# A change to a kernel

A Trainium2 kernel in Tile. Each change is traced through the code before it is run; then its result is given, and at the end why.

## The inputs

From the reference program:

~~~python
D_MODEL = 1024
BATCH = 1
SEQ = 512
DEPTH = 1
CHUNK = 64
RET_HEADS = 4
RET_QK_DIM = 256
RET_V_DIM = 256
RET_QK = RET_HEADS * RET_QK_DIM
RET_V = RET_HEADS * RET_V_DIM
POOL_WINDOWS = (2, 4, 8, 16)
POOL_GROUPS = 4
POOL_GROUP_DIM = 256
POOL_WIDTH = POOL_GROUPS * POOL_GROUP_DIM
N_BRANCH = 2
IN_WIDTH = 2 * RET_QK + 2 * RET_V + POOL_WIDTH + N_BRANCH * D_MODEL
D_FF = 2816
ROPE_BASE = 10000.0
NORM_EPS = 1e-6
FFN_RES_WEIGHT = 0.5
D_MIX = D_MODEL
D_CONV = D_MIX // 2
CONV_GROUPS = 8
CONV_GROUP_DIM = D_CONV // CONV_GROUPS
CONV_WIDTH = 3
GDN_HEADS = 4
GDN_HEAD_DIM = (D_MIX - D_CONV) // GDN_HEADS
GDN_WIDTH = GDN_HEADS * GDN_HEAD_DIM
GDN_CONV_WIDTH = 4
GDN_CHUNK = 64
D_IN_PROJ = 3 * D_CONV + 4 * GDN_WIDTH + 2 * GDN_HEADS
_drawn_inputs = setup_inputs
def setup_inputs(seed=0):
    out = dict(first_inputs(seed))
    for name, value in second_inputs(seed + 1).items():
        if name != "x":
            out[name + "_2"] = value
    return out
def setup_inputs(seed=0):
    import zlib
    import numpy as np
    out = dict(_drawn_inputs(seed))
    spreads = {}
    factors = {'norm_ffn1': 3.792,
     'norm_mix': 2.679,
     'gate_bias': 8.0,
     'pool_scale': 4.948,
     'norm_ffn2': 5.662,
     'gdn_dt_bias_2': 64.0,
     'gdn_out_norm_2': 3.844,
     'ffn2_norm_2': 3.477,
     'gdn_A_log_2': 8.0}
    for name, (base, spread) in spreads.items():
        noise = np.random.default_rng([zlib.crc32(name.encode()), seed]).standard_normal(out[name].shape)
        drawn = base * np.exp(spread * noise) if base else spread * noise
        out[name] = __import__('jax').numpy.asarray(drawn.astype(out[name].dtype))
    for name, factor in factors.items():
        out[name] = (out[name] * factor).astype(out[name].dtype)
    return out
~~~

## The kernel

This version passes the check below. Parts that the changes do not touch are left out, as marked.

~~~python
import math
from contextlib import ExitStack
import numpy as np
import concourse.bass as bass
import concourse.tile as tile
from concourse import mybir
from concourse._compat import with_exitstack
F32 = mybir.dt.float32
F32R = mybir.dt.float32r
I32 = mybir.dt.int32
AF = mybir.ActivationFunctionType
ALU = mybir.AluOpType
P = 128
T = 512
NT = T // P
D = 1024
KD = D // P
DFF = 2816
KF = DFF // P
EPS = 1e-6
SM = 1
RH = 4
GH = 4
CH = 64
NCH = T // CH
WINDOWS = (2, 4, 8, 16)
MAGIC = float(0x5F3759DF)
VEC_COLS = {}
# ... lines 29 to 37 left out
NVEC = _n
CONST_COLS = {}
# ... lines 40 to 46 left out
NCONST = _n
NKEEP = CONST_COLS["csum"][0]
def shape_constants():
    c = np.zeros((P, NCONST), np.float32)
    def put(name, a):
        o, w = CONST_COLS[name]
        c[: a.shape[0], o : o + w] = a.reshape(a.shape[0], w)
# ... lines 54 to 76 left out
    half = 128
# ... lines 78 to 87 left out
class Kern:
    def __init__(self, ctx, tc):
        self.ctx, self.tc, self.nc = ctx, tc, tc.nc
        self.n = 0
    def nm(self, s):
        self.n += 1
        return f"{s}_{self.n}"
    def pool(self, ctx, name, psum=False):
        kw = dict(space=bass.MemoryType.PSUM) if psum else {}
        return ctx.enter_context(self.tc.tile_pool(name=name, bufs=1, reuse_waits="tile", **kw))
@with_exitstack
def tile_blocks(ctx: ExitStack, tc: tile.TileContext, ins, out, stop=None):
    nc = tc.nc
    K = Kern(ctx, tc)
    nm = K.nm
    const = K.pool(ctx, "const")
# ... lines 104 to 108 left out
    vec = const.tile([P, NVEC], F32, name="vec")
    cst = const.tile([P, NKEEP], F32, name="cst")
    ones1 = const.tile([P, 1], F32, name="ones1")
    gcomb = const.tile([P, 8], F32, name="gcomb")
    def vcol(name, i=0, n=1):
        o = VEC_COLS[name][0] + i
        return vec[:, o : o + n]
    def cst_(name):
        o, w = CONST_COLS[name]
        return cst[:, o : o + w]
    h = [hp.tile([P, T], F32, name=f"h{k}") for k in range(KD)]
# ... lines 120 to 126 left out
    ident = cst_("ident")
    def tmp(cols=T, dtype=F32, rows=P):
        return tp.tile([rows, cols], dtype, name=nm("t"), tag="t", bufs=8)
    def split(dst_pool, tag, bufs, src, shape=None, scale=None):
        shape = shape or [P, T]
        hi = dst_pool.tile(shape, F32R, name=nm("hi"), tag=tag, bufs=bufs)
        lo = dst_pool.tile(shape, F32R, name=nm("lo"), tag=tag, bufs=bufs)
        split_into(hi, lo, src, scale)
        return hi, lo
    def split_into(hi, lo, src, scale=None):
        if scale is None:
            nc.scalar.activation(hi, src, AF.Copy)
            nc.vector.tensor_tensor(lo, src, hi.bitcast(F32), ALU.subtract)
        else:
            nc.scalar.activation(hi, src, AF.Copy, scale=scale)
            nc.vector.scalar_tensor_tensor(lo, src, scale, hi.bitcast(F32), ALU.mult, ALU.subtract)
    def weights(src, nk, m):
        raw = wp.tile([P, nk, m], F32, name=nm("wr"), tag="wr", bufs=3)
        nc.sync.dma_start(raw, src)
        wh = wp.tile([P, nk, m], F32R, name=nm("wh"), tag="wh", bufs=3)
        wl = wp.tile([P, nk, m], F32R, name=nm("wl"), tag="wl", bufs=3)
        split_into(wh, wl, raw)
        return wh, wl
    def mm3(ps, lh, ll, rh, rl, start, stop):
        nc.tensor.matmul(ps, lh, rh, start=start, stop=False)
        nc.tensor.matmul(ps, lh, rl, start=False, stop=False)
        nc.tensor.matmul(ps, ll, rh, start=False, stop=stop)
    def proj(psp, src, xs, tag="mm", bufs=5):
        wh, wl = weights(src, len(xs), P)
        ps = psp.tile([P, T], F32, name=nm("ps"), tag=tag, bufs=bufs)
        for k, (xh, xl) in enumerate(xs):
            mm3(ps, wh[:, k, :], wl[:, k, :], xh, xl, k == 0, k == len(xs) - 1)
        return ps
    def rsqrt_cols(src, n, scale):
        v = rp.tile([P, n], F32, name=nm("rv"), tag="rv", bufs=4)
        nc.vector.tensor_scalar(v, src, scale, EPS, ALU.mult, ALU.add)
        return newton(v, n)
    def newton(v, n):
        y = rp.tile([P, n], I32, name=nm("ry"), tag="ry", bufs=4)
        nc.vector.tensor_scalar(y, v.bitcast(I32), 1, None, ALU.logical_shift_right)
        nc.vector.tensor_scalar(y, y, -1.0, MAGIC, ALU.mult, ALU.add)
        a = rp.tile([P, n], F32, name=nm("ra"), tag="ra", bufs=4)
        b = rp.tile([P, n], F32, name=nm("rb"), tag="rb", bufs=12)
        yf = y.bitcast(F32)
        for it in range(3):
            nc.vector.tensor_tensor(a, yf, yf, ALU.mult)
            nc.vector.scalar_tensor_tensor(a, a, -0.5, v, ALU.mult, ALU.mult)
            nc.vector.scalar_tensor_tensor(b, a, 1.5, yf, ALU.add, ALU.mult)
            yf = b
        return b
    def spread(psp, cols, groups=1):
        ps = psp.tile([P, T], F32, name=nm("pb"), tag="sm", bufs=SM)
        m = P // groups
        for t in range(NT):
            for g in range(groups):
                nc.tensor.matmul(ps[g * m : (g + 1) * m, t * P : (t + 1) * P],
                                 cols[:, t, g : g + 1].to_broadcast([P, m]), ident, start=True, stop=True)
        return ps
    def col_sums(psp, sqs, n=1, rhs=None):
        rhs = ones1 if rhs is None else rhs
        ps = psp.tile([P, NT, n], F32, name=nm("pc"), tag="sm", bufs=SM)
        for t in range(NT):
            for j, s in enumerate(sqs):
                nc.tensor.matmul(ps[:, t, :], s[:, t * P : (t + 1) * P], rhs,
                                 start=(j == 0), stop=(j == len(sqs) - 1))
        return ps
    def col1(cols):
        return cols.rearrange("p (t o) -> p t o", o=1)
    class Prep:
        def __init__(self, gain, gain2=None, split=True):
            self.gain, self.gain2, self.split = gain, gain2, split
            self.xs = []
            self.acc = rp.tile([P, T], F32, name=nm("acc"), tag="acc", bufs=2)
            self.acc2 = rp.tile([P, T], F32, name=nm("acc"), tag="acc", bufs=2) if gain2 is not None else None
# ... lines 201 to 213 left out
        def scales(self, psp):
            cols = rsqrt_cols(col_sums(psp, [self.acc]).rearrange("p t o -> p (t o)"), NT, 1.0 / D)
            if self.acc2 is not None:
                ps = col_sums(psp, [self.acc2]).rearrange("p t o -> p (t o)")
                v = rp.tile([P, NT], F32, name=nm("rv"), tag="rv", bufs=4)
                nc.vector.tensor_tensor(v, ps, cols, ALU.mult)
                nc.vector.tensor_tensor(v, v, cols, ALU.mult)
                nc.vector.tensor_scalar(v, v, 1.0 / D, EPS, ALU.mult, ALU.add)
                c2 = newton(v, NT)
                nc.vector.tensor_tensor(c2, c2, cols, ALU.mult)
                return cols, [self.spread(psp, c) for c in (cols, c2)]
            return cols, self.spread(psp, cols)
        def spread(self, psp, cols):
            rb = rp.tile([P, T], F32, name=nm("rb"), tag="rbig", bufs=2)
            nc.scalar.activation(rb, spread(psp, col1(cols)), AF.Copy)
            return rb
    def ffn(xs, get_rb, w_in, w_out, nxt):
        with ExitStack() as c:
# ... lines 232 to 246 left out
            for d in range(KD):
                ps = psp.tile([P, T], F32, name=nm("ps"), tag="mm", bufs=6)
# ... lines 249 to 254 left out
    def mix1(prep, nxt):
        xs = prep.xs
        w = ins["w_in"]
        with ExitStack() as c:
            rt = K.pool(c, nm("ret"))
            rets = []
            with ExitStack() as c2:
# ... lines 262 to 264 left out
                cs = [atp.tile([P, T], F32, name=nm("cs")) for _ in range(2)]
# ... lines 266 to 270 left out
                for hd in range(RH):
                    dec = atp.tile([P, T], F32, name=nm("dec"), tag="dec", bufs=2)
# ... lines 273 to 287 left out
                    vh = atp.tile([P, NT, 256], F32R, name=nm("vh"), tag="v", bufs=4)
                    vl = atp.tile([P, NT, 256], F32R, name=nm("vl"), tag="v", bufs=4)
                    for t in range(NT):
                        pv = psp.tile([P, 256], F32, name=nm("pv"), tag="mm", bufs=3)
# ... lines 292 to 300 left out
                    ph = atp.tile([P, 1280], F32R, name=nm("ph"), tag="p", bufs=3)
                    pl = atp.tile([P, 1280], F32R, name=nm("pl"), tag="p", bufs=3)
                    for j in range(NT):
                        n = T - j * P
                        ps = psp.tile([P, T], F32, name=nm("psc"), tag="at", bufs=3)
# ... lines 306 to 314 left out
                    for e in range(2):
                        ps = psp.tile([P, T], F32, name=nm("pso"), tag="at", bufs=3)
# ... lines 317 to 340 left out
            with ExitStack() as c2:
                pp = K.pool(c2, nm("win"))
                PADC = 16
                for g, win in enumerate(WINDOWS):
# ... lines 345 to 348 left out
                    for e in range(2):
                        a = pp.tile([P, PADC + T], F32, name=nm("pa"), tag="pa", bufs=2)
# ... lines 351 to 354 left out
                        while s < win:
                            nxt_t = pp.tile([P, PADC + T], F32, name=nm("pw"), tag="pw", bufs=3)
# ... lines 357 to 366 left out
                    for dd in range(2):
                        ps = psp.tile([P, T], F32, name=nm("pm"), tag="mm", bufs=6)
# ... lines 369 to 393 left out
    def mix2(prep, nxt):
        xs = prep.xs
        w = ins["w_mix_in"]
        S = [P, NT, P]
        with ExitStack() as c:
            yp = K.pool(c, nm("yc"))
            yc, os_ = [], []
            with ExitStack() as c2:
# ... lines 402 to 404 left out
                rcol, rb = prep.scales(psp)
                gcst = cp.tile([P, NCONST - NKEEP], F32, name=nm("gcst"))
                nc.scalar.dma_start(gcst, ins["cst"][:, NKEEP:])
                def gc_(name, i=0):
                    o = CONST_COLS[name][0] - NKEEP + i * P
                    return gcst[:, o : o + P]
                def ct(n, dtype=F32):
                    return cp.tile([P, n], dtype, name=nm("c"), tag=f"c{n}", bufs=24)
                wbr = cp.tile([P, KD, 8], F32, name=nm("wbr"))
                nc.sync.dma_start(wbr, ins["w_ba"])
                wbh = cp.tile([P, KD, 8], F32R, name=nm("wbh"))
                wbl = cp.tile([P, KD, 8], F32R, name=nm("wbl"))
                split_into(wbh, wbl, wbr)
                ba = cp.tile([P, NT, 8], F32, name=nm("ba"))
                pba = psp.tile([P, NT, 8], F32, name=nm("pba"), tag="sm", bufs=SM)
                for t in range(NT):
                    sl = slice(t * P, (t + 1) * P)
                    for k in range(KD):
                        xh, xl = xs[k]
                        nc.tensor.matmul(pba[:, t, :], xh[:, sl], wbh[:, k, :], start=(k == 0), stop=False)
                        nc.tensor.matmul(pba[:, t, :], xh[:, sl], wbl[:, k, :], start=False, stop=False)
                        nc.tensor.matmul(pba[:, t, :], xl[:, sl], wbh[:, k, :], start=False, stop=(k == KD - 1))
                nc.vector.tensor_tensor(ba, pba, col1(rcol).to_broadcast([P, NT, 8]), ALU.mult)
                def th(x):
                    return x.rearrange("p (t q) -> p t q", q=4)
                def hb(x):
                    return x.rearrange("p (o q) -> p o q", o=1).to_broadcast([P, NT, 4])
# ... lines 432 to 452 left out
                pg = psp.tile([P, 16], F32, name=nm("pg"), tag="sm", bufs=SM)
                nc.tensor.matmul(pg, gc_("csum"), g, start=True, stop=True)
                nc.vector.tensor_copy(gc, pg)
                pg2 = psp.tile([P, 16], F32, name=nm("pg"), tag="sm", bufs=SM)
                nc.tensor.matmul(pg2, gc_("clast"), gc, start=True, stop=True)
# ... lines 458 to 461 left out
                def cb(a):
                    return a.rearrange("p (o c) -> p o c", o=1).to_broadcast(S)
                decs, gls = [], []
                for hd in range(GH):
                    pb = spread(psp, th(gc)[:, :, hd : hd + 1])
                    gl = ct(8)
                    nc.scalar.activation(gl, pb[:, CH - 1 :: CH], AF.Exp)
                    gls.append(gl)
                    dt_ = gp.tile(S, F32, name=nm("dec"), tag="dec", bufs=4)
                    for t in range(NT):
                        nc.vector.tensor_scalar(dt_[:, t, :], pb[:, t * P : (t + 1) * P],
                                                gc[:, 4 * t + hd : 4 * t + hd + 1], 0.0, ALU.subtract, ALU.min)
                    nc.vector.tensor_tensor(dt_, dt_, cb(gc_("negmask")), ALU.add)
                    nc.scalar.activation(dt_, dt_, AF.Exp)
                    decs.append(dt_)
                def conv(x_, names, i, kw):
                    nt = 12 if kw == 4 else 4
                    y = tmp()
                    nc.vector.tensor_scalar(y, x_, vcol(names, (kw - 1) * nt + i), None, ALU.mult)
                    for s in range(1, kw):
                        nc.vector.scalar_tensor_tensor(y[:, s:], x_[:, : T - s], vcol(names, (kw - 1 - s) * nt + i),
                                                       y[:, s:], ALU.mult, ALU.add)
                    return y
                def tile2(tag, bufs):
                    return gp.tile(S, F32, name=nm(tag), tag=tag, bufs=bufs)
                def flat(x):
                    return x.rearrange("p t c -> p (t c)")
                def bank():
                    return psp.tile(S, F32, name=nm("pg"), tag="g", bufs=3)
                def head(hd):
                    qkv = []
                    for s in range(3):
                        ps = proj(psp, w[12 + 4 * s + hd], xs, bufs=2)
                        x_ = tmp()
                        nc.vector.tensor_tensor(x_, ps, rb, ALU.mult)
                        y = conv(x_, "gdn_conv_w_2", 4 * s + hd, 4)
                        o = gp.tile([P, T], F32, name=nm("qkv"), tag="q" if s == 0 else "kv", bufs=2 if s == 0 else 3)
                        nc.scalar.activation(o, y, AF.Silu)
                        qkv.append(o)
                    q, k, v = qkv
                    sq, sk = tmp(), tmp()
                    nc.scalar.activation(sq, q, AF.Square)
                    nc.scalar.activation(sk, k, AF.Square)
                    rq = rsqrt_cols(col_sums(psp, [sq]).rearrange("p t o -> p (t o)"), NT, 1.0)
                    rk = rsqrt_cols(col_sums(psp, [sk]).rearrange("p t o -> p (t o)"), NT, 1.0)
                    bh, gch, egh, gdh = (th(x)[:, :, hd] for x in (beta, gc, eg, gd))
                    cols = cp.tile([P, NT, 3], F32, name=nm("c3"), tag="c3", bufs=2)
                    ckb, ckd = ct(4), ct(4)
                    nc.vector.tensor_scalar(cols[:, :, 0], rq, 1.0 / math.sqrt(P), None, ALU.mult)
                    nc.vector.tensor_tensor(cols[:, :, 1], rk, bh, ALU.mult)
                    nc.vector.tensor_tensor(cols[:, :, 2], cols[:, :, 0], egh, ALU.mult)
                    nc.vector.tensor_tensor(ckb, cols[:, :, 1], egh, ALU.mult)
                    nc.vector.tensor_tensor(ckd, rk, gdh, ALU.mult)
                    def tb(x):
                        return x.rearrange("p (t o) -> p t o", o=1).to_broadcast(S)
                    kb_, kd, vb = tile2("kb", 2), tile2("kd", 2), tile2("vb", 2)
                    pt = bank()
                    for t in range(NT):
                        nc.tensor.transpose(pt[:, t, :], k[:, t * P : (t + 1) * P], ident)
                    nc.vector.tensor_tensor(kb_, pt, tb(ckb), ALU.mult)
                    nc.vector.tensor_tensor(kd, pt, tb(ckd), ALU.mult)
                    pt = bank()
                    for t in range(NT):
                        nc.tensor.transpose(pt[:, t, :], v[:, t * P : (t + 1) * P], ident)
                    nc.vector.tensor_tensor(vb, pt, bh.rearrange("p (t o) -> p t o", o=1).to_broadcast(S), ALU.mult)
                    dk_ = tile2("dk", 1)
                    nc.vector.tensor_tensor(dk_, decs[hd], tb(rk), ALU.mult)
                    at, u_ = tile2("at", 2), tile2("u", 1)
                    for dst, rhs, qi in ((u_, k, 1), (at, q, 0)):
                        pgm = bank()
                        for t in range(NT):
                            sl = slice(t * P, (t + 1) * P)
                            nc.tensor.matmul(pgm[:, t, :], k[:, sl], rhs[:, sl], start=True, stop=True)
                        nc.vector.tensor_tensor(dst, pgm, dk_, ALU.mult)
                        pb = spread(psp, cols[:, :, qi : qi + 1])
                        nc.vector.tensor_tensor(flat(dst), flat(dst), pb, ALU.mult)
                    pb = spread(psp, cols[:, :, 2:3])
                    nc.vector.tensor_tensor(q, q, pb, ALU.mult)
                    lt = tile2("lt", 1)
# ... lines 541 to 544 left out
                    zu, zt = tile2("zu", 3), tile2("zt", 2)
                    nc.vector.tensor_tensor(zu, u_, cb(gc_("m0u")), ALU.mult)
                    nc.vector.tensor_tensor(zu, cb(ident), zu, ALU.subtract)
                    nc.vector.tensor_tensor(zt, lt, cb(gc_("ml")), ALU.mult)
                    nc.vector.tensor_tensor(zt, cb(ident), zt, ALU.subtract)
                    for lv in range(1, 6):
                        lk = tile2("lk", 2)
                        nc.gpsimd.tensor_tensor(lk, lt, cb(gc_("ml", lv)), ALU.mult)
# ... lines 553 to 557 left out
                        pz = bank()
                        for t in range(NT):
                            nc.tensor.matmul(pz[:, t, :], zt[:, t, :], y[:, t, :], start=True, stop=True)
                        if lv < 5:
# ... lines 562 to 564 left out
                            nc.vector.tensor_tensor(zt, zt, pz2, ALU.subtract)
                        nc.vector.tensor_tensor(zu, zu, pz, ALU.subtract)
                    pw = bank()
                    for t in range(NT):
                        nc.tensor.matmul(pw[:, t, :], kb_[:, t, :], zu[:, t, :], start=True, stop=True)
                    wt = tile2("wt", 2)
                    nc.scalar.activation(wt, pw, AF.Copy, scale=-1.0)
                    st = gp.tile([P, P], F32, name=nm("st"), tag="st", bufs=2)
                    nc.vector.memset(st, 0.0)
                    po = psp.tile([P, T], F32, name=nm("po"), tag="o", bufs=1)
                    for ci in range(NCH):
# ... lines 576 to 578 left out
                        if half == 0:
                            vn = gp.tile([P, P], F32, name=nm("vn"), tag="vn", bufs=3)
                            pss = psp.tile([P, 4, P], F32, name=nm("pss"), tag="s", bufs=1)
                        pv = pss[:, 2 * half, :]
                        nc.tensor.matmul(pv[r, :], zu[:, t, r], vb[:, t, :], start=True, stop=False)
                        nc.tensor.matmul(pv[r, :], wt[:, t, r], st, start=False, stop=True)
                        nc.scalar.activation(vn[r, :], pv[r, :], AF.Copy)
                        nc.tensor.matmul(po[:, oc], st, q[:, oc], start=True, stop=False)
                        nc.tensor.matmul(po[:, oc], vn[r, :], at[r, t, r], start=False, stop=True)
                        if ci < NCH - 1:
                            ps_ = pss[:, 2 * half + 1, :]
                            nc.tensor.matmul(ps_, kd[r, t, :], vn[r, :], start=True, stop=True)
                            nc.vector.scalar_tensor_tensor(st, st, gls[hd][:, ci : ci + 1], ps_, ALU.mult, ALU.add)
                    o = yp.tile([P, T], F32, name=nm("o"), tag="o", bufs=4)
# ... lines 593 to 595 left out
                    cols = rsqrt_cols(col_sums(psp, [sq]).rearrange("p t o -> p (t o)"), NT, 1.0 / P)
                    pb = spread(psp, col1(cols))
                    nc.vector.scalar_tensor_tensor(o, o, vcol("gdn_out_norm_2"), pb, ALU.mult, ALU.mult)
                    ps = proj(psp, w[24 + hd], xs, bufs=2)
                    zz = tmp()
                    nc.vector.tensor_tensor(zz, ps, rb, ALU.mult)
                    nc.scalar.activation(zz, zz, AF.Silu)
                    nc.vector.tensor_tensor(o, o, zz, ALU.mult)
                    os_.append(o)
                def short(i):
                    pa = proj(psp, w[4 + i], xs, bufs=2)
                    ca = tmp()
                    nc.vector.tensor_tensor(ca, pa, rb, ALU.mult)
                    pb_ = proj(psp, w[8 + i], xs, bufs=2)
                    chh = tmp()
                    nc.vector.tensor_tensor(chh, pb_, rb, ALU.mult)
                    nc.vector.tensor_tensor(chh, chh, ca, ALU.mult)
                    y = conv(chh, "conv_short_w_2", i, 3)
                    pc_ = proj(psp, w[i], xs, bufs=2)
                    nc.vector.tensor_tensor(y, y, rb, ALU.mult)
                    yy = yp.tile([P, T], F32, name=nm("yy"), tag="yy", bufs=4)
                    nc.vector.tensor_tensor(yy, pc_, y, ALU.mult)
                    sq = tmp()
                    nc.scalar.activation(sq, yy, AF.Square)
                    cols = rsqrt_cols(col_sums(psp, [sq], 2, cst_("gone")).rearrange("p t o -> p (t o)"), 2 * NT, 1.0 / 64)
                    pb = spread(psp, cols.rearrange("p (t o) -> p t o", o=2), 2)
                    nc.vector.scalar_tensor_tensor(yy, yy, vcol("conv_out_norm_2", i), pb, ALU.mult, ALU.mult)
                    yc.append(yy)
                for hd in range(GH):
                    head(hd)
                for i in range(4):
                    short(i)
# ... lines 628 to 634 left out
    def dump():
        for k in range(KD):
            nc.sync.dma_start(out[k * P : (k + 1) * P, :], h[k])
    def gain(name):
        return vcol(name, 0, 8)
    prep = Prep(gain("norm_ffn1"))
# ... lines 641 to 643 left out
    ffn(prep.xs, lambda psp, p=prep: p.scales(psp)[1], ins["ffn1_w_in"], ins["ffn1_w_out"], nxt)
    if stop == 1:
        return dump()
    prep, nxt = nxt, Prep(gain("norm_ffn2"))
# ... lines 648 to 650 left out
    prep, nxt = nxt, Prep(gcomb, gain("norm_final"))
    ffn(prep.xs, lambda psp, p=prep: p.scales(psp)[1], ins["ffn2_w_in"], ins["ffn2_w_out"], nxt)
    prep, nxt = nxt, Prep(gain("mix_norm_2"))
    def scale_residual(psp, p=prep):
        ra, rab = p.scales(psp)[1]
        for k in range(KD):
            nc.vector.scalar_tensor_tensor(h[k], h[k], vcol("norm_final", k), ra, ALU.mult, ALU.mult)
        return rab
# ... lines 659 to 661 left out
    prep, nxt = nxt, Prep(gain("ffn2_norm_2"))
# ... lines 663 to 665 left out
    prep, nxt = nxt, Prep(None, split=False)
    ffn(prep.xs, lambda psp, p=prep: p.scales(psp)[1], ins["ffn2_w_in_2"], ins["ffn2_w_out_2"], nxt)
    with ExitStack() as c:
        psp = K.pool(c, "psend", psum=True)
        rb = nxt.scales(psp)[1]
# ... lines 671 to 674 left out
def _tiles(w):
    k, n = w.shape
    return np.ascontiguousarray(
        w.reshape(k // P, P, n // P, P).transpose(2, 1, 0, 3).reshape(n // P, P, k)
    )
def _cols(v):
    return np.asarray(v).reshape(-1, P).T
# ... lines 682 to 710 left out
def kernel(**inputs):
    import concourse.bacc as _bacc
    from concourse.bass_utils import run_bass_kernel_spmd as _run
    nc, arrays = build(inputs)
    r = _run(nc, [arrays], core_ids=[0])
    return np.ascontiguousarray(r.results[0]["out_dram"].T)[None]
def build(inputs, stop=None):
# ... lines 718 to 721 left out
    for name, a in lay.items():
        arrays[f"in_{name}"] = a
        ap = nc.dram_tensor(f"in_{name}", a.shape, mybir.dt.from_np(a.dtype), kind="ExternalInput").ap()
# ... lines 725 to 727 left out
    out = nc.dram_tensor("out_dram", (D, T), F32, kind="ExternalOutput").ap()
# ... lines 729 to 734 left out
~~~

## The check

Each version is built for the chip and then run in the instruction-level simulator with its race detector on. The run must end, and the outputs must be finite and agree with the reference within bounds. A version can fail by a data race, a semaphore race, a deadlock, NaN or inf, wrong values, a read of memory that it has not written, or a refusal by the build. The simulator fills memory that was never written with NaN and refuses most reads of bytes that still belong to an earlier tile. Tile gives a tile its slot at its first write; tiles of one tag take their slots in the order in which the code first writes them, while other ready work may be reordered; a deadlock over slots is found when the kernel is built. The race detector takes semaphore waits and drains, with what follows from them, as order. Queue order serves between TensorE's matmuls and transposes, except in the row-tile case below; on another engine it does not order a compute instruction's write after an earlier compute instruction's read, whatever the distance. It also counts as data races, when nothing orders them, two engines on one PSUM bank and 32-partition quadrant, reads included; two matmuls from different row tiles of one tiling mode into one bank and quadrant; and two Pool instructions in which different Q7 cores both read or both write the same 16 partitions, the cores being counted from each operand's start partition. A wait on an engine's compute instruction covers its earlier compute instructions. Most reads of SBUF or PSUM bytes last written under another tensor's name are refused, padding included.

## Change 1, to the kernel above

~~~diff
--- before.py
+++ after.py
@@ -18,7 +18,6 @@
 DFF = 2816
 KF = DFF // P
 EPS = 1e-6
-SM = 1
 RH = 4
 GH = 4
 CH = 64
@@ -100,6 +99,7 @@
     nc = tc.nc
     K = Kern(ctx, tc)
     nm = K.nm
+    SM = [("sm", 1)]
     const = K.pool(ctx, "const")
     hp = K.pool(ctx, "hres")
     xp = K.pool(ctx, "xsplit")
@@ -175,16 +175,18 @@
             yf = b
         return b
     def spread(psp, cols, groups=1):
-        ps = psp.tile([P, T], F32, name=nm("pb"), tag="sm", bufs=SM)
+        ps = psp.tile([P, T], F32, name=nm("pb"), tag=SM[0][0], bufs=SM[0][1])
+        spread_into(ps, cols, groups)
+        return ps
+    def spread_into(ps, cols, groups=1):
         m = P // groups
         for t in range(NT):
             for g in range(groups):
                 nc.tensor.matmul(ps[g * m : (g + 1) * m, t * P : (t + 1) * P],
                                  cols[:, t, g : g + 1].to_broadcast([P, m]), ident, start=True, stop=True)
-        return ps
     def col_sums(psp, sqs, n=1, rhs=None):
         rhs = ones1 if rhs is None else rhs
-        ps = psp.tile([P, NT, n], F32, name=nm("pc"), tag="sm", bufs=SM)
+        ps = psp.tile([P, NT, n], F32, name=nm("pc"), tag=SM[0][0], bufs=SM[0][1])
         for t in range(NT):
             for j, s in enumerate(sqs):
                 nc.tensor.matmul(ps[:, t, :], s[:, t * P : (t + 1) * P], rhs,
@@ -397,38 +399,60 @@
         S = [P, NT, P]
         with ExitStack() as c:
             yp = K.pool(c, nm("yc"))
-            yc, os_ = [], []
+            yc, os_ = [None] * 4, [None] * GH
             with ExitStack() as c2:
                 gp = K.pool(c2, nm("gdn"))
                 cp = K.pool(c2, nm("gcols"))
                 psp = K.pool(c2, nm("psg"), psum=True)
-                rcol, rb = prep.scales(psp)
+                SM[0] = ("g", 3)
                 gcst = cp.tile([P, NCONST - NKEEP], F32, name=nm("gcst"))
                 nc.scalar.dma_start(gcst, ins["cst"][:, NKEEP:])
-                def gc_(name, i=0):
+                def gk(name, i=0):
                     o = CONST_COLS[name][0] - NKEEP + i * P
                     return gcst[:, o : o + P]
-                def ct(n, dtype=F32):
-                    return cp.tile([P, n], dtype, name=nm("c"), tag=f"c{n}", bufs=24)
+                def ct(n, bufs=24):
+                    return cp.tile([P, n], F32, name=nm("c"), tag=f"c{n}", bufs=bufs)
+                def tile2(tag, bufs):
+                    return gp.tile(S, F32, name=nm(tag), tag=tag, bufs=bufs)
+                def bank(shape=S):
+                    return psp.tile(shape, F32, name=nm("pg"), tag="g", bufs=3)
+                def flat(x):
+                    return x.rearrange("p t c -> p (t c)")
+                def th(x):
+                    return x.rearrange("p (t q) -> p t q", q=4)
+                def hb(x):
+                    return x.rearrange("p (o q) -> p o q", o=1).to_broadcast([P, NT, 4])
+                def cb(a):
+                    return a.rearrange("p (o c) -> p o c", o=1).to_broadcast(S)
+                def tb(x):
+                    return x.rearrange("p (t o) -> p t o", o=1).to_broadcast(S)
+                def tok_sums(parts, n, rhs):
+                    ps = bank([P, NT, len(parts) * n])
+                    for t in range(NT):
+                        for j, s in enumerate(parts):
+                            nc.tensor.matmul(ps[:, t, j * n : (j + 1) * n], s[:, t * P : (t + 1) * P], rhs,
+                                             start=True, stop=True)
+                    return ps
+                def spread2(cols, groups=1):
+                    ps = bank([P, T])
+                    spread_into(ps, cols, groups)
+                    return ps
                 wbr = cp.tile([P, KD, 8], F32, name=nm("wbr"))
                 nc.sync.dma_start(wbr, ins["w_ba"])
                 wbh = cp.tile([P, KD, 8], F32R, name=nm("wbh"))
                 wbl = cp.tile([P, KD, 8], F32R, name=nm("wbl"))
                 split_into(wbh, wbl, wbr)
+                pba = psp.tile([P, T], F32, name=nm("pba"), tag="o", bufs=1)
+                for k, (xh, xl) in enumerate(xs):
+                    mm3(pba[:8], wbh[:, k, :], wbl[:, k, :], xh, xl, k == 0, k == KD - 1)
+                rcol, rb = prep.scales(psp)
+                bas = tmp()
+                nc.scalar.activation(bas[:8], pba[:8], AF.Copy)
+                pbt = bank([P, NT, 8])
+                for t in range(NT):
+                    nc.tensor.transpose(pbt[:, t, :], bas[:8, t * P : (t + 1) * P], ident[:8, :8])
                 ba = cp.tile([P, NT, 8], F32, name=nm("ba"))
-                pba = psp.tile([P, NT, 8], F32, name=nm("pba"), tag="sm", bufs=SM)
-                for t in range(NT):
-                    sl = slice(t * P, (t + 1) * P)
-                    for k in range(KD):
-                        xh, xl = xs[k]
-                        nc.tensor.matmul(pba[:, t, :], xh[:, sl], wbh[:, k, :], start=(k == 0), stop=False)
-                        nc.tensor.matmul(pba[:, t, :], xh[:, sl], wbl[:, k, :], start=False, stop=False)
-                        nc.tensor.matmul(pba[:, t, :], xl[:, sl], wbh[:, k, :], start=False, stop=(k == KD - 1))
-                nc.vector.tensor_tensor(ba, pba, col1(rcol).to_broadcast([P, NT, 8]), ALU.mult)
-                def th(x):
-                    return x.rearrange("p (t q) -> p t q", q=4)
-                def hb(x):
-                    return x.rearrange("p (o q) -> p o q", o=1).to_broadcast([P, NT, 4])
+                nc.vector.tensor_tensor(ba, pbt, col1(rcol).to_broadcast([P, NT, 8]), ALU.mult)
                 beta, ea, z, g = ct(16), ct(4), ct(16), ct(16)
                 nc.scalar.activation(th(beta), ba[:, :, 0:4], AF.Exp, scale=-1.0)
                 nc.vector.tensor_scalar(beta, beta, 1.0, None, ALU.add)
@@ -450,111 +474,109 @@
                 nc.vector.scalar_tensor_tensor(z, a_, 2.0, z, ALU.mult, ALU.add)
                 nc.vector.scalar_tensor_tensor(th(g), th(z), -1.0, hb(ea), ALU.mult, ALU.mult)
                 gc, gd, eg = ct(16), ct(16), ct(16)
-                pg = psp.tile([P, 16], F32, name=nm("pg"), tag="sm", bufs=SM)
-                nc.tensor.matmul(pg, gc_("csum"), g, start=True, stop=True)
+                pg = bank([P, 16])
+                nc.tensor.matmul(pg, gk("csum"), g, start=True, stop=True)
                 nc.vector.tensor_copy(gc, pg)
-                pg2 = psp.tile([P, 16], F32, name=nm("pg"), tag="sm", bufs=SM)
-                nc.tensor.matmul(pg2, gc_("clast"), gc, start=True, stop=True)
+                pg2 = bank([P, 16])
+                nc.tensor.matmul(pg2, gk("clast"), gc, start=True, stop=True)
                 nc.vector.tensor_tensor(gd, pg2, gc, ALU.subtract)
                 nc.vector.tensor_scalar(gd, gd, 0.0, None, ALU.min)
                 nc.scalar.activation(gd, gd, AF.Exp)
                 nc.scalar.activation(eg, gc, AF.Exp)
-                def cb(a):
-                    return a.rearrange("p (o c) -> p o c", o=1).to_broadcast(S)
-                decs, gls = [], []
-                for hd in range(GH):
-                    pb = spread(psp, th(gc)[:, :, hd : hd + 1])
+                def decay(hd):
+                    pb = spread2(th(gc)[:, :, hd : hd + 1])
                     gl = ct(8)
                     nc.scalar.activation(gl, pb[:, CH - 1 :: CH], AF.Exp)
-                    gls.append(gl)
-                    dt_ = gp.tile(S, F32, name=nm("dec"), tag="dec", bufs=4)
-                    for t in range(NT):
-                        nc.vector.tensor_scalar(dt_[:, t, :], pb[:, t * P : (t + 1) * P],
-                                                gc[:, 4 * t + hd : 4 * t + hd + 1], 0.0, ALU.subtract, ALU.min)
-                    nc.vector.tensor_tensor(dt_, dt_, cb(gc_("negmask")), ALU.add)
-                    nc.scalar.activation(dt_, dt_, AF.Exp)
-                    decs.append(dt_)
+                    er = tile2("er", 2)
+                    nc.scalar.activation(flat(er), pb, AF.Exp)
+                    dec = tile2("dec", 2)
+                    for t in range(NT):
+                        nc.vector.scalar_tensor_tensor(dec[:, t, :], pb[:, t * P : (t + 1) * P],
+                                                       gc[:, 4 * t + hd : 4 * t + hd + 1], gk("negmask"),
+                                                       ALU.subtract, ALU.min)
+                    nc.scalar.activation(dec, dec, AF.Exp)
+                    return gl, er, dec
                 def conv(x_, names, i, kw):
                     nt = 12 if kw == 4 else 4
                     y = tmp()
-                    nc.vector.tensor_scalar(y, x_, vcol(names, (kw - 1) * nt + i), None, ALU.mult)
+                    nc.scalar.activation(y, x_, AF.Copy, scale=vcol(names, (kw - 1) * nt + i))
                     for s in range(1, kw):
                         nc.vector.scalar_tensor_tensor(y[:, s:], x_[:, : T - s], vcol(names, (kw - 1 - s) * nt + i),
                                                        y[:, s:], ALU.mult, ALU.add)
                     return y
-                def tile2(tag, bufs):
-                    return gp.tile(S, F32, name=nm(tag), tag=tag, bufs=bufs)
-                def flat(x):
-                    return x.rearrange("p t c -> p (t c)")
-                def bank():
-                    return psp.tile(S, F32, name=nm("pg"), tag="g", bufs=3)
-                def head(hd):
-                    qkv = []
-                    for s in range(3):
-                        ps = proj(psp, w[12 + 4 * s + hd], xs, bufs=2)
-                        x_ = tmp()
-                        nc.vector.tensor_tensor(x_, ps, rb, ALU.mult)
-                        y = conv(x_, "gdn_conv_w_2", 4 * s + hd, 4)
-                        o = gp.tile([P, T], F32, name=nm("qkv"), tag="q" if s == 0 else "kv", bufs=2 if s == 0 else 3)
-                        nc.scalar.activation(o, y, AF.Silu)
-                        qkv.append(o)
-                    q, k, v = qkv
+                def gproj(i):
+                    wh, wl = weights(w[i], KD, P)
+                    ps = psp.tile([P, T], F32, name=nm("ps"), tag="mm", bufs=2)
+                    for k, (xh, xl) in enumerate(xs):
+                        mm3(ps, wh[:, k, :], wl[:, k, :], xh, xl, k == 0, k == KD - 1)
+                        yield
+                    return ps
+                def chain(hd, dd, q, k, v):
+                    gl, er, dec = dd
+                    bh, egh, gdh = (th(x)[:, :, hd] for x in (beta, eg, gd))
+                    pk = bank()
+                    for t in range(NT):
+                        nc.tensor.transpose(pk[:, t, :], k[:, t * P : (t + 1) * P], ident)
+                    kd, ke, vi = tile2("kd", 2), tile2("ke", 2), tile2("vi", 2)
+                    nc.vector.tensor_tensor(kd, pk, tb(gdh), ALU.mult)
+                    nc.vector.tensor_tensor(ke, pk, tb(egh), ALU.mult)
                     sq, sk = tmp(), tmp()
+                    nc.scalar.activation(sk, k, AF.Square)
                     nc.scalar.activation(sq, q, AF.Square)
-                    nc.scalar.activation(sk, k, AF.Square)
-                    rq = rsqrt_cols(col_sums(psp, [sq]).rearrange("p t o -> p (t o)"), NT, 1.0)
-                    rk = rsqrt_cols(col_sums(psp, [sk]).rearrange("p t o -> p (t o)"), NT, 1.0)
-                    bh, gch, egh, gdh = (th(x)[:, :, hd] for x in (beta, gc, eg, gd))
-                    cols = cp.tile([P, NT, 3], F32, name=nm("c3"), tag="c3", bufs=2)
-                    ckb, ckd = ct(4), ct(4)
-                    nc.vector.tensor_scalar(cols[:, :, 0], rq, 1.0 / math.sqrt(P), None, ALU.mult)
-                    nc.vector.tensor_tensor(cols[:, :, 1], rk, bh, ALU.mult)
-                    nc.vector.tensor_tensor(cols[:, :, 2], cols[:, :, 0], egh, ALU.mult)
-                    nc.vector.tensor_tensor(ckb, cols[:, :, 1], egh, ALU.mult)
-                    nc.vector.tensor_tensor(ckd, rk, gdh, ALU.mult)
-                    def tb(x):
-                        return x.rearrange("p (t o) -> p t o", o=1).to_broadcast(S)
-                    kb_, kd, vb = tile2("kb", 2), tile2("kd", 2), tile2("vb", 2)
-                    pt = bank()
-                    for t in range(NT):
-                        nc.tensor.transpose(pt[:, t, :], k[:, t * P : (t + 1) * P], ident)
-                    nc.vector.tensor_tensor(kb_, pt, tb(ckb), ALU.mult)
-                    nc.vector.tensor_tensor(kd, pt, tb(ckd), ALU.mult)
-                    pt = bank()
-                    for t in range(NT):
-                        nc.tensor.transpose(pt[:, t, :], v[:, t * P : (t + 1) * P], ident)
-                    nc.vector.tensor_tensor(vb, pt, bh.rearrange("p (t o) -> p t o", o=1).to_broadcast(S), ALU.mult)
-                    dk_ = tile2("dk", 1)
-                    nc.vector.tensor_tensor(dk_, decs[hd], tb(rk), ALU.mult)
-                    at, u_ = tile2("at", 2), tile2("u", 1)
-                    for dst, rhs, qi in ((u_, k, 1), (at, q, 0)):
-                        pgm = bank()
-                        for t in range(NT):
-                            sl = slice(t * P, (t + 1) * P)
-                            nc.tensor.matmul(pgm[:, t, :], k[:, sl], rhs[:, sl], start=True, stop=True)
-                        nc.vector.tensor_tensor(dst, pgm, dk_, ALU.mult)
-                        pb = spread(psp, cols[:, :, qi : qi + 1])
-                        nc.vector.tensor_tensor(flat(dst), flat(dst), pb, ALU.mult)
-                    pb = spread(psp, cols[:, :, 2:3])
-                    nc.vector.tensor_tensor(q, q, pb, ALU.mult)
-                    lt = tile2("lt", 1)
+                    yield
+                    pq = bank()
+                    for t in range(NT):
+                        sl = slice(t * P, (t + 1) * P)
+                        nc.tensor.matmul(pq[:, t, :], k[:, sl], q[:, sl], start=True, stop=True)
+                    at = tile2("at", 2)
+                    nc.vector.tensor_tensor(at, pq, dec, ALU.mult)
+                    nc.gpsimd.tensor_tensor(q, q, flat(er), ALU.mult)
+                    yield
+                    vv = ct(8)
+                    pn = tok_sums([sq, sk], 1, ones1)
+                    nc.vector.tensor_scalar(vv.rearrange("p (t j) -> p t j", j=2), pn, 1.0, EPS, ALU.mult, ALU.add)
+                    r2 = newton(vv, 8).rearrange("p (t j) -> p t j", j=2)
+                    v2 = vv.rearrange("p (t j) -> p t j", j=2)
+                    rq, irk, es = ct(4), ct(4), ct(4)
+                    nc.vector.tensor_scalar(rq, r2[:, :, 0], 1.0 / math.sqrt(P), None, ALU.mult)
+                    nc.vector.tensor_tensor(irk, v2[:, :, 1], r2[:, :, 1], ALU.mult)
+                    nc.vector.tensor_tensor(es, r2[:, :, 1], r2[:, :, 1], ALU.mult)
+                    nc.vector.tensor_tensor(es, es, bh, ALU.mult)
+                    yield
+                    pm = bank()
+                    for t in range(NT):
+                        sl = slice(t * P, (t + 1) * P)
+                        nc.tensor.matmul(pm[:, t, :], k[:, sl], k[:, sl], start=True, stop=True)
+                    u_ = tile2("u", 1)
+                    for t in range(NT):
+                        nc.vector.scalar_tensor_tensor(u_[:, t, :], pm[:, t, :], es[:, t : t + 1], dec[:, t, :],
+                                                       ALU.mult, ALU.mult)
+                    yield
+                    pv_ = bank()
+                    for t in range(NT):
+                        nc.tensor.transpose(pv_[:, t, :], v[:, t * P : (t + 1) * P], ident)
+                    nc.vector.tensor_tensor(vi, pv_, tb(irk), ALU.mult)
+                    yield
+                    lt = tile2("lt", 2)
                     pt = bank()
                     for t in range(NT):
                         nc.tensor.transpose(pt[:, t, :], u_[:, t, :], ident)
                     nc.scalar.activation(lt, pt, AF.Copy)
                     zu, zt = tile2("zu", 3), tile2("zt", 2)
-                    nc.vector.tensor_tensor(zu, u_, cb(gc_("m0u")), ALU.mult)
+                    nc.gpsimd.tensor_tensor(zu, u_, cb(gk("m0u")), ALU.mult)
                     nc.vector.tensor_tensor(zu, cb(ident), zu, ALU.subtract)
-                    nc.vector.tensor_tensor(zt, lt, cb(gc_("ml")), ALU.mult)
+                    nc.gpsimd.tensor_tensor(zt, lt, cb(gk("ml")), ALU.mult)
                     nc.vector.tensor_tensor(zt, cb(ident), zt, ALU.subtract)
+                    yield
                     for lv in range(1, 6):
                         lk = tile2("lk", 2)
-                        nc.gpsimd.tensor_tensor(lk, lt, cb(gc_("ml", lv)), ALU.mult)
+                        nc.gpsimd.tensor_tensor(lk, lt, cb(gk("ml", lv)), ALU.mult)
                         py = bank()
                         for t in range(NT):
                             nc.tensor.matmul(py[:, t, :], lk[:, t, :], zu[:, t, :], start=True, stop=True)
                         y = tile2("y", 2)
                         nc.scalar.activation(y, py, AF.Copy)
+                        yield
                         pz = bank()
                         for t in range(NT):
                             nc.tensor.matmul(pz[:, t, :], zt[:, t, :], y[:, t, :], start=True, stop=True)
@@ -562,13 +584,16 @@
                             pz2 = bank()
                             for t in range(NT):
                                 nc.tensor.matmul(pz2[:, t, :], y[:, t, :], zt[:, t, :], start=True, stop=True)
+                        nc.vector.tensor_tensor(zu, zu, pz, ALU.subtract)
+                        if lv < 5:
                             nc.vector.tensor_tensor(zt, zt, pz2, ALU.subtract)
-                        nc.vector.tensor_tensor(zu, zu, pz, ALU.subtract)
+                        yield
                     pw = bank()
                     for t in range(NT):
-                        nc.tensor.matmul(pw[:, t, :], kb_[:, t, :], zu[:, t, :], start=True, stop=True)
+                        nc.tensor.matmul(pw[:, t, :], ke[:, t, :], zu[:, t, :], start=True, stop=True)
                     wt = tile2("wt", 2)
                     nc.scalar.activation(wt, pw, AF.Copy, scale=-1.0)
+                    yield
                     st = gp.tile([P, P], F32, name=nm("st"), tag="st", bufs=2)
                     nc.vector.memset(st, 0.0)
                     po = psp.tile([P, T], F32, name=nm("po"), tag="o", bufs=1)
@@ -578,53 +603,93 @@
                         oc = slice(ci * CH, (ci + 1) * CH)
                         if half == 0:
                             vn = gp.tile([P, P], F32, name=nm("vn"), tag="vn", bufs=3)
-                            pss = psp.tile([P, 4, P], F32, name=nm("pss"), tag="s", bufs=1)
-                        pv = pss[:, 2 * half, :]
-                        nc.tensor.matmul(pv[r, :], zu[:, t, r], vb[:, t, :], start=True, stop=False)
+                            pv = psp.tile([P, P], F32, name=nm("pv"), tag="s", bufs=2)
+                            nc.tensor.matmul(pv, zu[:, t, :], vi[:, t, :], start=True, stop=False)
                         nc.tensor.matmul(pv[r, :], wt[:, t, r], st, start=False, stop=True)
-                        nc.scalar.activation(vn[r, :], pv[r, :], AF.Copy)
+                        nc.scalar.activation(vn[r, :], pv[r, :], AF.Copy, scale=es[r, t : t + 1])
                         nc.tensor.matmul(po[:, oc], st, q[:, oc], start=True, stop=False)
+                        yield
                         nc.tensor.matmul(po[:, oc], vn[r, :], at[r, t, r], start=False, stop=True)
                         if ci < NCH - 1:
-                            ps_ = pss[:, 2 * half + 1, :]
+                            ps_ = psp.tile([P, P], F32, name=nm("pst"), tag="s", bufs=2)
                             nc.tensor.matmul(ps_, kd[r, t, :], vn[r, :], start=True, stop=True)
-                            nc.vector.scalar_tensor_tensor(st, st, gls[hd][:, ci : ci + 1], ps_, ALU.mult, ALU.add)
+                            nc.vector.scalar_tensor_tensor(st, st, gl[:, ci : ci + 1], ps_, ALU.mult, ALU.add)
+                        yield
                     o = yp.tile([P, T], F32, name=nm("o"), tag="o", bufs=4)
                     nc.scalar.activation(o, po, AF.Copy)
                     sq = tmp()
                     nc.scalar.activation(sq, o, AF.Square)
-                    cols = rsqrt_cols(col_sums(psp, [sq]).rearrange("p t o -> p (t o)"), NT, 1.0 / P)
-                    pb = spread(psp, col1(cols))
+                    yield
+                    pn = tok_sums([sq], 1, ones1).rearrange("p t o -> p (t o)")
+                    vv = ct(4)
+                    nc.vector.tensor_tensor(vv, rq, rq, ALU.mult)
+                    nc.vector.tensor_tensor(vv, vv, pn, ALU.mult)
+                    nc.vector.tensor_scalar(vv, vv, 1.0 / P, EPS, ALU.mult, ALU.add)
+                    ro = newton(vv, 4)
+                    nc.vector.tensor_tensor(ro, ro, rq, ALU.mult)
+                    yield
+                    yield
+                    pb = spread2(col1(ro))
                     nc.vector.scalar_tensor_tensor(o, o, vcol("gdn_out_norm_2"), pb, ALU.mult, ALU.mult)
-                    ps = proj(psp, w[24 + hd], xs, bufs=2)
-                    zz = tmp()
-                    nc.vector.tensor_tensor(zz, ps, rb, ALU.mult)
-                    nc.scalar.activation(zz, zz, AF.Silu)
-                    nc.vector.tensor_tensor(o, o, zz, ALU.mult)
-                    os_.append(o)
-                def short(i):
-                    pa = proj(psp, w[4 + i], xs, bufs=2)
-                    ca = tmp()
-                    nc.vector.tensor_tensor(ca, pa, rb, ALU.mult)
-                    pb_ = proj(psp, w[8 + i], xs, bufs=2)
-                    chh = tmp()
-                    nc.vector.tensor_tensor(chh, pb_, rb, ALU.mult)
-                    nc.vector.tensor_tensor(chh, chh, ca, ALU.mult)
-                    y = conv(chh, "conv_short_w_2", i, 3)
-                    pc_ = proj(psp, w[i], xs, bufs=2)
-                    nc.vector.tensor_tensor(y, y, rb, ALU.mult)
-                    yy = yp.tile([P, T], F32, name=nm("yy"), tag="yy", bufs=4)
-                    nc.vector.tensor_tensor(yy, pc_, y, ALU.mult)
+                    os_[hd] = o
+                def short_end(i, yy):
                     sq = tmp()
                     nc.scalar.activation(sq, yy, AF.Square)
-                    cols = rsqrt_cols(col_sums(psp, [sq], 2, cst_("gone")).rearrange("p t o -> p (t o)"), 2 * NT, 1.0 / 64)
-                    pb = spread(psp, cols.rearrange("p (t o) -> p t o", o=2), 2)
+                    yield
+                    pn = tok_sums([sq], 2, cst_("gone")).rearrange("p t o -> p (t o)")
+                    cols = rsqrt_cols(pn, 2 * NT, 1.0 / 64)
+                    yield
+                    yield
+                    pb = spread2(cols.rearrange("p (t o) -> p t o", o=2), 2)
                     nc.vector.scalar_tensor_tensor(yy, yy, vcol("conv_out_norm_2", i), pb, ALU.mult, ALU.mult)
-                    yc.append(yy)
-                for hd in range(GH):
-                    head(hd)
-                for i in range(4):
-                    short(i)
+                    yc[i] = yy
+                chains, waiting = [], []
+                def main():
+                    for hd in range(GH):
+                        dd = decay(hd)
+                        qkv = [None] * 3
+                        for s in (1, 0, 2):
+                            ps = yield from gproj(12 + 4 * s + hd)
+                            x_ = tmp()
+                            nc.vector.tensor_tensor(x_, ps, rb, ALU.mult)
+                            y = conv(x_, "gdn_conv_w_2", 4 * s + hd, 4)
+                            o = gp.tile([P, T], F32, name=nm("qkv"), tag="q" if s == 0 else "kv", bufs=3)
+                            nc.scalar.activation(o, y, AF.Silu)
+                            qkv[s] = o
+                        waiting.append(chain(hd, dd, *qkv))
+                    for i in range(4):
+                        pa = yield from gproj(4 + i)
+                        ca = tmp()
+                        nc.vector.tensor_tensor(ca, pa, rb, ALU.mult)
+                        pb_ = yield from gproj(8 + i)
+                        chh = tmp()
+                        nc.vector.tensor_tensor(chh, pb_, rb, ALU.mult)
+                        nc.vector.tensor_tensor(chh, chh, ca, ALU.mult)
+                        y = conv(chh, "conv_short_w_2", i, 3)
+                        pc_ = yield from gproj(i)
+                        nc.vector.tensor_tensor(y, y, rb, ALU.mult)
+                        yy = yp.tile([P, T], F32, name=nm("yy"), tag="yy", bufs=4)
+                        nc.vector.tensor_tensor(yy, pc_, y, ALU.mult)
+                        chains.append(short_end(i, yy))
+                    for hd in range(GH):
+                        ps = yield from gproj(24 + hd)
+                        zz = gp.tile([P, T], F32, name=nm("z"), tag="z", bufs=1)
+                        nc.vector.tensor_tensor(zz, ps, rb, ALU.mult)
+                        nc.scalar.activation(zz, zz, AF.Silu)
+                        while os_[hd] is None:
+                            yield
+                        nc.vector.tensor_tensor(os_[hd], os_[hd], zz, ALU.mult)
+                for _ in main():
+                    for ch in list(chains):
+                        if next(ch, True):
+                            chains.remove(ch)
+                    while waiting and len(chains) < 2:
+                        chains.append(waiting.pop(0))
+                while chains:
+                    for ch in list(chains):
+                        if next(ch, True):
+                            chains.remove(ch)
+            SM[0] = ("sm", 1)
             ysp = K.pool(c, nm("ys"))
             psp = K.pool(c, nm("pso"), psum=True)
             ys = [split(ysp, "ys", 16, y) for y in yc + os_]
~~~

### Trace

1. The hunks in order.
 - The module constant `SM` becomes a local list `SM = [("sm", 1)]`.
 - `spread` and `col_sums` read their tag and bufs from `SM[0]`. `spread_into` is split out.
 - In `mix2`, `SM[0] = ("g", 3)`. The helpers move up, and `ct` loses its dtype argument.
 - `pg` and `pg2` move to tag "g". `decay` adds "er" 2 and cuts "dec" from 4 to 2.
 - `conv` starts on ScalarE. `gproj` is a generator.
 - `head` becomes the generator `chain`, with tags kd, ke, vi, at, u, lt, zu, zt, lk, y, wt, st, vn, and c4/c8 columns.
 - The recurrence uses tag "s" with 2 bufs in place of `pss`.
 - `short_end`, `main` and the driver loop interleave the work. `SM[0]` is restored at the end.

2. PSUM space. Before: mm 2 + sm 1 + g 3 + o 1 + s 1 = 8 banks. After: mm 2 + g 3 + o 1 + s 2 = 8, if nothing in this pool still asks for "sm". `prep.scales(psp)` runs after `SM[0] = ("g", 3)`, and every printed `pc` and `pb` goes through `SM[0]`. The restore comes before the next pool. An unseen line using `bufs=SM` is left out and is not guessed at. The count is exactly full.

3. `pba`. `mm3(pba[:8], wbh[:, k, :], ...)` has K=128, M=8, N=512 fp32, which is one bank. `start` is set at k=0 only. The copy reads only `pba[:8]`. The transpose takes `bas[:8, 128 columns]` with `ident[:8, :8]` and gives [128, 8] at `pbt[:, t, :]`. Four transposes fill all 32 columns read by `ba`. Each byte read has a writer. The "o" slot is freed by the `bas` copy, which precedes any `po`.

4. When do the chains run? `next(ch, True)` returns None at a yield and True at the end, so removal works. Each `gproj` yields 8 times, so a head takes 24 ticks. Chain 0 is appended on the resume leading to tick 25 and enters `chains` after that tick's advances, so its call n falls at tick 25+n. Chain 1 is at 49+n, chain 2 at 73+n, chain 3 at 97+n. Chain yields are 6 up to `zt`, 10 for five levels (7 to 16), then 17 after `wt`, 18 to 33 for eight `ci`, and 34 after the `o` copy. Call 37 ends the chain.

5. Can two chains hold `po` ("o", bufs=1) at once? That would be serious. The second chain's `st`,`q` matmul would wait on `po`, its update of `st` would wait on that matmul, and its `pv` and `ps_` would hold both "s" slots that the first chain needs. `po` lives from call 18 to call 34. That gives ticks 43–59 for chain 0, 67–83 for chain 1, 91–107 for chain 2 and 115–131 for chain 3. The 24-tick spacing exceeds the 17-call life, so no two overlap. `while waiting and len(chains) < 2` does not delay an entry either: chain 0 ends at 62, chain 1 at 86, chain 2 at 110, before the entries at 73, 97 and the first `short_end` at 121.

6. Tag "s" within one chain. ci=0 writes `pv` (slot 0) and `ps_` (slot 1, read by the `st` update in the same segment). At ci=1 `pv[64:128]` is copied to `vn` before the new `ps_` is first written. At ci=2 the new `pv` needs a free slot, and the earlier `pv` has been copied to `vn` by then. At ci=6 the pattern is the same; ci=7 allocates no `ps_`. Each slot's last reader precedes the new first write in code order.

7. Tag "g", 3 slots, shared by main and two chains. `pk`, `pq`, `pn`, `pm`, `pv_`, `pt`, `py`, `pw`, the decay `pb` and the final `pb` are each read before the next yield. `pz` and `pz2` together take two, with both reads in the same segment. No bank crosses a yield, so interleaving adds no hold.

8. SBUF slots across yields.
 - "dec" 2: `decay(2)` writes on the resume to tick 49; dec 0 was last read at call 4, tick 29. `decay(3)` at 73 follows tick 53.
 - "kv" 3 in order k0 v0 k1 v1 k2 v2: v1 (tick 49) needs k0, last read at tick 29. k2 (tick 57) needs v0, last read at tick 30. v2 (tick 73) needs k1, last read at tick 53.
 - "q" 3: q3 comes at tick 89, while q0 ends at tick 57.
 - "u" 1: calls 4–6, starts 24 apart.
 - kd, ke, vi, at, wt, st with 2: chain hd ends before hd+2 enters.
 - "t" 8: the longest hold is `ca` or `y` over 8 ticks, against a handful of `sq`/`sk`.
 - "rb" 12: `ro` and `cols` cross two yields only. c4 totals 17 of 24 and c8 8 of 24 in printed lines.
 - "z" 1: `zz` is consumed before the next head's. By tick 200 all `os_` are set, so `while os_[hd] is None` never spins.

9. PSUM accumulation in `pv`. `matmul(pv, zu[:, t, :], vi[:, t, :], start=True)` sets the bits for all four quadrants. Both halves then add with `start=False`. The Trainium skill's PSUM page says a `first_mm` clears the whole bank in its quadrants. Could another start strike between the halves? `ps_` now has its own bank, so the ci=0 start there leaves the bits of `pv[64:128]` alone. In `po`, each start belongs to one column range, and the earlier ranges are finished data. `tok_sums` starts and stops each column with a single matmul.

10. Row tiles. `vn[r, :]` and `kd[r, t, :]` alternate row tiles 0 and 64. Into `po`, the ci=1 write needs `vn`, from `pv`, from `st`, from the ci=0 `ps_` matmul, issued after the ci=0 `po` write. That wait covers the earlier TensorE work. The two `ps_` lie in tiles separated by a release.

11. Algebra. Let p be the new `pv`, es = rk²·beta, and vn = es·p equal to rk times the old vn. The old system, multiplied by rk and divided by es, reads p_i + Σ k_i·k_j·dec·es_j·p_j = v_i/rk_i − e^g k_i·S. `u_` scales partition j by `es[:, t]`, `vi` uses `irk` = (sum+eps)·rsqrt, and `ke` carries `egh`. `at` and `kd` drop rk, which `vn` now carries. rq is dropped from `q` and `at`, and comes back through `vv = rq²·pn/P + EPS` and `ro·rq`. That matches the old norm exactly, EPS included.

12. `min(x, negmask)` against `min(x, 0) + negmask`: equal where the mask is 0. Where it is strongly negative both exponentials vanish. The mask values are left out (shape_constants), but a mask of this kind was already added before an Exp. `exp(pb)` equals the old `eg` spread over columns. The gates are non-positive, so it cannot overflow.

13. Operand legality. The new Pool multiplies read `q`, `er`, `u_`, `lt` and `gcst`, all SBUF starting at partition 0, so the Q7 cores split them alike. Each VectorE instruction has at most one PSUM tensor. The Copy activations take [P,1] pointer scales; the Trainium skill's ScalarE page gives scale as an immediate or per-partition pointer. `es[r, t : t + 1]` starts at the same partition as `pv[r, :]`.

14. SBUF growth. The 2 KiB tiles in `gp` go from 31 to 33, so +4 KiB, less the small c3. The full total needs `xp` lines that are left out. `ct(n, bufs=24)` would misread a dtype passed in the omitted gate lines, and none is printed.

15. Weighing. No fault is established. The riskiest new access is a chain's first write of `po` beside another chain. It closes by `waiting.append(chain(hd, dd, *qkv))` coming once per 24 yields against 17 calls of `po` life. The leftover risk is SBUF space and the omitted lines. The forecast is a pass.

Verdict before the run: it passes the check (chance of passing: 80 in 100).

### Result

The version passed the check.

## Why change 1 passed

A near version deadlocked:

~~~text
DeadlockException: Deadlock detected!
Tile st_2258_12722 (needed by I-12723, InstMemset from kernel.py::599) is waiting for a slot of tag 'st' of pool 'gdn_1911' (bufs=2); all of that tag's slots are held by st_2075_11934, st_2165_12318.
Tile kd_2126_12150 (needed by I-12153, InstTensorTensor from kernel.py::522) is waiting for a slot of tag 'kd' of pool 'gdn_1911' (bufs=2); all of that tag's slots are held by kd_1976_11499, kd_2042_11789.
Tile at_2136_12188 (needed by I-12189, InstTensorTensor from kernel.py::533) is waiting for a slot of tag 'at' of pool 'gdn_1911' (bufs=2); all of that tag's slots are held by at_1982_11519, at_2050_11821.
[cut]
~~~

From that version to this one:

~~~diff
--- before.py
+++ after.py
@@ -19,5 +19,4 @@
 KF = DFF // P
 EPS = 1e-6
-PERIOD = 2
 RH = 4
 GH = 4
@@ -645,5 +644,5 @@
                     nc.vector.scalar_tensor_tensor(yy, yy, vcol("conv_out_norm_2", i), pb, ALU.mult, ALU.mult)
                     yc[i] = yy
-                chains = []
+                chains, waiting = [], []
                 def main():
                     for hd in range(GH):
@@ -658,5 +657,5 @@
                             nc.scalar.activation(o, y, AF.Silu)
                             qkv[s] = o
-                        chains.append(chain(hd, dd, *qkv))
+                        waiting.append(chain(hd, dd, *qkv))
                     for i in range(4):
                         pa = yield from gproj(4 + i)
@@ -681,14 +680,14 @@
                             yield
                         nc.vector.tensor_tensor(os_[hd], os_[hd], zz, ALU.mult)
-                n = 0
                 for _ in main():
-                    n += 1
-                    if n % PERIOD == 0:
-                        for ch in list(chains):
-                            if next(ch, True):
-                                chains.remove(ch)
-                for ch in chains:
-                    for _ in ch:
-                        pass
+                    for ch in list(chains):
+                        if next(ch, True):
+                            chains.remove(ch)
+                    while waiting and len(chains) < 2:
+                        chains.append(waiting.pop(0))
+                while chains:
+                    for ch in list(chains):
+                        if next(ch, True):
+                            chains.remove(ch)
             SM[0] = ("sm", 1)
             ysp = K.pool(c, nm("ys"))
~~~

The easiest place to break was slot life across the interleaved chains: `po` has one buffer, and `kd`, `at` and `st` have two each. The passing loop runs `next(ch, True)` on every tick of `main()`. Heads enter every 24 ticks, and a chain ends at its 37th call. Chain 0 therefore runs ticks 26 to 62, chain 1 runs 50 to 86, and chain 2 starts at 74. At most two chains are live, and `po`, held for calls 18 to 34, never overlaps (43–59, 67–83, and so on). By this count `len(chains) < 2` never delays an entry, so the rate does the work and the cap is a guard.

The near version advanced chains only when `n % PERIOD == 0`, with `PERIOD = 2`. Counted by hand, chain 0 then ends at tick 98, while chain 2 makes its first call at tick 74. A third `kd` is wanted while both slots are held, as the message says: `kd_2126` waits on `kd_1976` and `kd_2042`, and `at` and `st` stand the same way. `po` would overlap too: chain 0 holds it over ticks 60–92, and chain 1 wants it at 84. Which wait closes the cycle is not printed in the cut message. Likely it is shared PSUM slots, held by a later chain, that the earlier one needs. The slot rule comes from the message and the checker's slot order.

On a chip. No chip run of this version is shown, and a pass in the simulator leaves that open.

The trace in hindsight. Steps 4 and 5 decided it, with step 8 for the two-buffer tags. Recounted: 37 calls per chain, 24 ticks per head, 17 calls of `po` life, 8 PSUM banks, 33 tiles against 31, and 17 of 24 printed c4 columns all hold. Step 5 correctly saw that the cap does not bind. It reasoned about a `po` overlap, while the printed message names `st`, `kd` and `at`, which step 8 covers. Steps 2, 8, 12 and 14 left unseen `bufs=SM` uses, gate-line columns, mask values and the SBUF total open; the result settles these for the build and the simulator only.

To carry over. When generators interleave work over shared pool tags, count the ticks between entries against the calls for which each tile is held, and check that the number of overlapping holders never exceeds `bufs`. Do this for the one-buffer PSUM tag and for the two-buffer SBUF tags.
